# A change to a kernel

A Trainium2 kernel in raw Bass. Each change is traced through the code before it is run; then its result is given, and at the end why.

## The inputs

From the reference program:

~~~python
D_MODEL = 1024
BATCH = 1
SEQ = 256
DEPTH = 2
EPS = 1e-6
MIX_DIM = D_MODEL
CONV_DIM = MIX_DIM // 2
CONV_GROUPS = 8
CONV_K = 3
LSTM_HEADS = 4
LSTM_DIM = MIX_DIM - CONV_DIM
LSTM_DH = LSTM_DIM // LSTM_HEADS
CHUNK = 128
OFF_XIN = 0
OFF_B = OFF_XIN + CONV_DIM
OFF_C = OFF_B + CONV_DIM
OFF_Q = OFF_C + CONV_DIM
OFF_K = OFF_Q + LSTM_DIM
OFF_V = OFF_K + LSTM_DIM
OFF_O = OFF_V + LSTM_DIM
OFF_IF = OFF_O + LSTM_DIM
IN_COLS = OFF_IF + 2 * LSTM_HEADS
N_MEM = 256
X_HEADS = 4
X_DH = D_MODEL // X_HEADS
P_HEADS = 8
N_KEYS = 128
N_EXPERTS = N_KEYS * N_KEYS
P_QDIM = 256
P_HALF = P_QDIM // 2
TOPK = 16
PEER_BLOCK = 128
kernel_name = 'hybrid_conv_mlstm_peer_block'
_drawn_inputs = setup_inputs
def setup_inputs(seed: int = 0) -> dict:
    key = jax.random.key(seed)
    ks = jax.random.split(key, 24)
    def nrm(k, shape, scale):
        return jax.random.normal(k, shape, jnp.float32) * scale
    x = nrm(ks[0], (BATCH, SEQ, D_MODEL), 1.0)
    mem = nrm(ks[1], (BATCH, N_MEM, D_MODEL), 1.0)
    g_mix = 1.0 + nrm(ks[2], (DEPTH, D_MODEL), 0.02)
    w_in = nrm(ks[3], (DEPTH, D_MODEL, IN_COLS), D_MODEL ** -0.5)
    b_i = nrm(ks[4], (DEPTH, LSTM_HEADS), 0.1)
    b_f = 3.0 + nrm(ks[5], (DEPTH, LSTM_HEADS), 0.1)
    b_if = jnp.concatenate([b_i, b_f], axis=-1)
    conv_w = nrm(ks[6], (DEPTH, CONV_K, CONV_DIM), CONV_K ** -0.5)
    conv_b = nrm(ks[7], (DEPTH, CONV_DIM), 0.02)
    g_head = 1.0 + nrm(ks[8], (DEPTH, LSTM_DIM), 0.02)
    w_out = nrm(ks[9], (DEPTH, MIX_DIM, D_MODEL), MIX_DIM ** -0.5)
    g_xattn = 1.0 + nrm(ks[10], (DEPTH, D_MODEL), 0.02)
    g_mem = 1.0 + nrm(ks[11], (DEPTH, D_MODEL), 0.02)
    w_xq = nrm(ks[12], (DEPTH, D_MODEL, D_MODEL), D_MODEL ** -0.5)
    w_xk = nrm(ks[13], (DEPTH, D_MODEL, D_MODEL), D_MODEL ** -0.5)
    w_xv = nrm(ks[14], (DEPTH, D_MODEL, D_MODEL), D_MODEL ** -0.5)
    w_xo = nrm(ks[15], (DEPTH, D_MODEL, D_MODEL), D_MODEL ** -0.5)
    g_ffn = 1.0 + nrm(ks[16], (DEPTH, D_MODEL), 0.02)
    w_pq = nrm(ks[17], (DEPTH, D_MODEL, P_HEADS * P_QDIM), D_MODEL ** -0.5)
    sub_keys = nrm(ks[18], (DEPTH, P_HEADS, 2, N_KEYS, P_HALF), P_HALF ** -0.5)
    u_experts = nrm(ks[19], (DEPTH, N_EXPERTS, D_MODEL), D_MODEL ** -0.5)
    v_experts = nrm(ks[20], (DEPTH, N_EXPERTS, D_MODEL), 0.25)
    g_final = 1.0 + nrm(ks[21], (D_MODEL,), 0.02)
    return {'x': x, 'mem': mem, 'g_mix': g_mix, 'w_in': w_in, 'b_if': b_if, 'conv_w': conv_w,
            'conv_b': conv_b, 'g_head': g_head, 'w_out': w_out, 'g_xattn': g_xattn, 'g_mem': g_mem,
            'w_xq': w_xq, 'w_xk': w_xk, 'w_xv': w_xv, 'w_xo': w_xo, 'g_ffn': g_ffn, 'w_pq': w_pq,
            'sub_keys': sub_keys, 'u_experts': u_experts, 'v_experts': v_experts, 'g_final': g_final}
def setup_inputs(seed=0):
    import zlib
    import numpy as np
    out = dict(_drawn_inputs(seed))
    spreads = {}
    factors = {'g_xattn': 7.31, 'g_mem': 5.779, 'g_final': 7.542, 'g_ffn': 3.146}
    for name, (base, spread) in spreads.items():
        noise = np.random.default_rng([zlib.crc32(name.encode()), seed]).standard_normal(out[name].shape)
        drawn = base * np.exp(spread * noise) if base else spread * noise
        out[name] = __import__('jax').numpy.asarray(drawn.astype(out[name].dtype))
    for name, factor in factors.items():
        out[name] = (out[name] * factor).astype(out[name].dtype)
    return out
~~~

## The kernel

This version passes the check below. Parts that the changes do not touch are left out, as marked.

~~~python
from contextlib import ExitStack
import concourse.bass as bass
from concourse import mybir
FP32 = mybir.dt.float32
F32R = mybir.dt.float32r
U32 = mybir.dt.uint32
ALU = mybir.AluOpType
ACT = mybir.ActivationFunctionType
AX = mybir.AxisListType
ds = bass.ds
P = 128
D = 1024
KB = D // P
T = 256
TB = T // P
NMEM = 256
DEPTH = 2
EPS = 1e-6
LH = 4
LSTM_SCALE = 128 ** -0.5
XH = 4
X_SCALE = 256 ** -0.5
# ... lines 23 to 27 left out
IN_SLABS, K_SLABS, OUT_SLABS, Q_SLABS, XV_SLABS, XO_SLABS, PQ_SLABS = 28, 8, 8, 8, 8, 8, 16
# ... lines 29 to 34 left out
XV_AT = Q_AT + Q_SLABS
XO_AT = XV_AT + XV_SLABS
PQ_AT = XO_AT + XO_SLABS
U_AT = PQ_AT + PQ_SLABS
V_AT = U_AT + U_SLABS
SLABS = V_AT + V_SLABS
Z_Q, Z_K, Z_V, Z_O, Z_B, Z_U, Z_C = range(0, IN_SLABS, 4)
Z_ORDER = (12, 16, 20, 24, 0, 8, 4)
RING = 4
# ... lines 44 to 49 left out
G_MIX, G_MEM, G_XATTN, G_FFN = 0, 8, 16, 24
G_HEAD, CONV_W, CONV_B, B_IF, W_IF = 32, 36, 48, 52, 60
N_PARAM = W_IF + KB * 8
USE_MIX, USE_MEM, USE_Y, USE_XATTN, USE_AO, USE_FFN, USES = range(7)
XN_INDEX = {USE_MIX: 0, USE_MEM: 1, USE_Y: 2, USE_XATTN: 3, USE_FFN: 4}
XN_USES = len(XN_INDEX)
PRE_MIX, PRE_FFN = 0, 1
X_PARTS = 4
CHUNKED = 2 * KB
NORM_MIX, NORM_MEM, NORM_XATTN, NORM_FFN, NORMS = range(5)
# ... lines 60 to 68 stand in the diff
        self.eng, self.sem, self.n = eng, sem, 0
    def mark(self, ins):
        ins.then_inc(self.sem, 1)
        self.n += 1
    def join(self):
        self.eng.wait_ge(self.sem, self.n)
    def link(self, ins):
        self.mark(ins)
        self.join()
    def restart(self):
        self.join()
        self.eng.sem_clear(self.sem)
        self.n = 0
def trunk(nc, x, mem, slabs, params, sub_keys, out):
    ctx = ExitStack()
    with ctx:
# ... lines 85 to 101 left out
        xT = sb("xT", [P, KB, T])
        act_at = top[0]
        act_hi = sb("act_hi", [P, KB, T], F32R)
        act_lo = sb("act_lo", [P, KB, T], F32R)
        hot_col = at("hot_col", act_at, [P, RING, 4, P])
        y_nat = [at(f"y_nat{b}", act_at + (2 * b + 1) * RING * T * 4, [P, 2, 512]) for b in range(TB)]
        hot_row = at("hot_row", act_at + RING * 4 * P * 4, [P, RING, 4, P])
        ident = sb("ident", [P, P])
        eps = sb("eps", [P, 1])
        ones = sb("ones", [P, P])
        tri = sb("tri", [P, P])
        iota = sb("iota", [P, P])
        par = sb("par", [P, N_PARAM])
        wif_hi = sb("wif_hi", [P, KB, 8], F32R)
        wif_lo = sb("wif_lo", [P, KB, 8], F32R)
        rowT = sb("rowT", [P, T])
        colT = sb("colT", [P, T])
        gateT = sb("gateT", [P, T])
        ngateT = sb("ngateT", [P, T])
# ... lines 121 to 133 left out
        v_mem = tmp("v_mem", 24, [P, 2, D])
# ... lines 135 to 155 left out
        rstd = tmp("rstd", 102, [P, T])
# ... lines 157 to 159 left out
        sq = tmp("sq", 104, [P, KB, T])
        xn = tmp("xn", 112, [P, KB, T])
        skT = tmp("skT", 120, [P, SETS, NKEYS])
        qT = tmp("qT", 32, [P, KB, T])
        prob = tmp("prob", 40, [P, 2 * XH, NMEM])
        probT = tmp("probT", 48, [P, 2, XH, T])
        rmax = tmp("rmax", 97, [P, 8])
        nmax = tmp("nmax", 97.25, [P, 8])
        rsum = tmp("rsum", 97.5, [P, 8])
        rinv = tmp("rinv", 97.75, [P, 8])
# ... lines 170 to 188 left out
        ps = ctx.enter_context(nc.psum_tensor("ps", [P, 8, 512], FP32))
        def pair(b0, n):
            return ps[:, b0:b0 + n // 2, :].rearrange("p b (i t) -> p (b i) t", i=2)
        def sem(name):
            return ctx.enter_context(nc.semaphore(name))
        raw_loaded = [sem(f"raw_loaded{j}") for j in range(RING)]
        hi_ready, lo_ready, slab_done = sem("hi_ready"), sem("lo_ready"), sem("slab_done")
        act_evac, dve_evac = sem("act_evac"), sem("dve_evac")
        x_loaded, x_ffn, par_loaded = sem("x_loaded"), sem("x_ffn"), sem("par_loaded")
        mem_loaded, keys_loaded, out_stored = sem("mem_loaded"), sem("keys_loaded"), sem("out_stored")
        consts, const_step, pool_step = sem("consts"), sem("const_step"), sem("pool_step")
        sq_ready, ms_ready, xn_ready = sem("sq_ready"), sem("ms_ready"), sem("xn_ready")
        root_ready, hroot_ready, d2_ready = sem("root_ready"), sem("hroot_ready"), sem("d2_ready")
        act_hi_ready, act_ready = sem("act_hi_ready"), sem("act_ready")
        wif_hi_ready, wif_ready, gates_mm = sem("wif_hi_ready"), sem("wif_ready"), sem("gates_mm")
        nf_ready, lnf_ready, ls_ready = sem("nf_ready"), sem("lnf_ready"), sem("ls_ready")
        cum_ready, r_ready, rows_mm = sem("cum_ready"), sem("r_ready"), sem("rows_mm")
        eb_ready, e_ready, bc_mm, pre_hi_ready = sem("eb_ready"), sem("e_ready"), sem("bc_mm"), sem("pre_hi_ready")
# ... lines 207 to 213 stand in the diff
        xs_mm, nmax_ready, exp_ready, prob_ready = sem("xs_mm"), sem("nmax_ready"), sem("exp_ready"), sem("prob_ready")
        pt_mm, pt_dve, pt_act, xo_mm = sem("pt_mm"), sem("pt_dve"), sem("pt_act"), sem("xo_mm")
        sc_mm, sc_evac, fin_ready, gexp_ready = sem("sc_mm"), sem("sc_evac"), sem("fin_ready"), sem("gexp_ready")
        keys_read, decoded, ret_mm, cols_ready = sem("keys_read"), sem("decoded"), sem("ret_mm"), sem("cols_ready")
        hot_act_ready, y_ready, y_act_ready, y_mm = sem("hot_act_ready"), sem("y_ready"), sem("y_act_ready"), sem("y_mm")
        hot_col_ready, hot_row_ready, gate_mm = sem("hot_col_ready"), sem("hot_row_ready"), sem("gate_mm")
        gated_ready, ga_hi_ready, ga_ready = sem("gated_ready"), sem("ga_hi_ready"), sem("ga_ready")
        settled = sem("settled")
        act_step, dve_step, out_ready = sem("act_step"), sem("dve_step"), sem("out_ready")
        def settle(eng):
            eng.sem_inc(settled, 1)
        block = ctx.enter_context(nc.Block())
        @block.sync
        def _(sp):
            def load(j, slab):
                sp.dma_start(raw[:, j, :], slab).then_inc(raw_loaded[j], 16)
            sp.dma_start(xT[:], x).then_inc(x_loaded, 16)
            for j in range(RING):
                load(j, slabs[j])
            with sp.Fori(1, DEPTH * SLABS // RING) as g:
                for j in range(RING):
                    sp.wait_ge(lo_ready, g * RING + (j - RING + 1))
                    load(j, slabs[ds(g * RING + j, 1)].rearrange("o p f -> (o p) f"))
# ... lines 237 to 245 stand in the diff
            nc.gpsimd.memset(ones[:], 1.0).then_inc(const_step, 1)
            nc.gpsimd.memset(eps[:], EPS).then_inc(consts, 1)
            pool.wait_ge(const_step, 2)
            nc.gpsimd.affine_select(out=ident[:], in_=ident[:], compare_op=ALU.not_equal, fill=1.0,
                                    base=0, pattern=[[-1, P]], channel_multiplier=1).then_inc(consts, 1)
            nc.gpsimd.affine_select(out=tri[:], in_=ones[:], compare_op=ALU.is_ge, fill=0.0,
                                    base=0, pattern=[[1, P]], channel_multiplier=-1).then_inc(consts, 1)
            nc.gpsimd.iota(iota[:], [[1, P]], base=0, channel_multiplier=0,
                           allow_small_or_imprecise_dtypes=True).then_inc(consts, 1)
            pool.dma_start(par[:], params[0]).then_inc(par_loaded, 16)
            def scale(dst, count, evacs, xns):
# ... lines 257 to 261 left out
            with pool.Fori(0, DEPTH) as layer:
                pool.wait_ge(x_ffn, layer * X_PARTS + X_PARTS)
# ... lines 264 to 266 left out
                pool.wait_ge(slab_done, layer * SLABS + XO_AT)
                pool.dma_start(skT[:], sub_keys[ds(layer, 1)].rearrange("o p s k -> (o p) s k")).then_inc(keys_loaded, 16)
                scale(qpT, RING, layer * ACT_EVS + PQ_EV + RING + RING, layer * (2 * XN_USES) + 2 * XN_INDEX[USE_FFN] + 1)
                pool.wait_ge(act_ready, (layer + 1) * (2 * USES))
                settle(pool)
                pool.dma_start(par[:], params[ds(layer + 1, 1)].rearrange("o p f -> (o p) f")).then_inc(par_loaded, 16)
                pool.wait_ge(cols_ready, layer + 1)
                pool.wait_ge(slab_done, layer * SLABS + V_AT)
                settle(pool)
# ... lines 276 to 289 stand in the diff
            def turn(layer, at0, g, j, evac):
                act.wait_ge(slab_done, layer * SLABS + at0 + g * RING + j + 1)
                if evac is not None:
                    evac(j, g * RING + j).then_inc(act_evac, 1)
                act.wait_ge(raw_loaded[j], (layer * (SLABS // RING) + (at0 // RING + 2) + g) * 16)
                nc.scalar.activation(w_hi[:, j].rearrange("p k c -> p (k c)"), raw[:, j, :],
                                     ACT.Copy).then_inc(hi_ready, 1)
            def group(layer, at0, evac=None, slots=range(RING)):
                for j in slots:
                    turn(layer, at0, 0, j, evac)
            def section(layer, at0, slabs_n, evac=None):
                with act.Fori(0, slabs_n // RING) as g:
                    for j in range(RING):
                        turn(layer, at0, g, j, evac)
            def copy_to(dst, first=0):
# ... lines 305 to 313 stand in the diff
            def x_group(layer, at0, ev, pre=None):
                for n in range(KB):
                    act.wait_ge(dve_evac, layer * DVE_EVS + ev + RING + n + 1)
                    if pre is not None:
                        pre_part(n, pre)
                    nc.scalar.activation(sq[:, n, :], xT[:, n, :], ACT.Square, scale=D ** -0.5).then_inc(sq_chunk, 1)
                    turn(layer, at0 + n // RING * RING, 0, n % RING, None)
            def operand_hi(layer, use, free_at=None, dst=act_hi, order=(0, 1)):
                if free_at is not None:
                    act.wait_ge(slab_done, layer * SLABS + free_at)
                for i, half in enumerate(order):
                    act.wait_ge(xn_ready, layer * (2 * XN_USES) + 2 * XN_INDEX[use] + i + 1)
                    nc.scalar.activation(dst[:, 4 * half:4 * half + 4], xn[:, 4 * half:4 * half + 4],
                                         ACT.Copy).then_inc(act_hi_ready, 1)
            act.wait_ge(consts, 4)
            nc.scalar.sem_inc(act_evac, RING)
            for j in range(RING):
                act.wait_ge(raw_loaded[j], 16)
                nc.scalar.activation(w_hi[:, j].rearrange("p k c -> p (k c)"), raw[:, j, :],
                                     ACT.Copy).then_inc(hi_ready, 1)
            with act.Fori(0, DEPTH) as layer:
                act.wait_ge(par_loaded, layer * 16 + 16)
                for k in range(KB):
                    if k % 2 == 0:
                        act.wait_ge(x_ffn, layer * X_PARTS + k // 2 + 1)
                    pre_part(k, G_MIX)
                squares(xT)
                nc.scalar.activation(wif_hi[:].rearrange("p k c -> p (k c)"), par[:, W_IF:W_IF + KB * 8],
                                     ACT.Copy).then_inc(wif_hi_ready, 1)
# ... lines 343 to 349 left out
                nc.scalar.activation(ef[:], ef[:], ACT.Ln, bias=1.0).then_inc(lnf_ready, 1)
# ... lines 351 to 359 left out
                nc.scalar.activation(e_row[:], e_row[:], ACT.Exp, scale=-1.0).then_inc(e_ready, 1)
                group(layer, Z_O, copy_to(zT, Z_O), (0, 1))
                act.wait_ge(arg_ready, layer + 1)
                nc.scalar.activation(arg[:], arg[:], ACT.Exp, scale=-1.0).then_inc(dw_ready, 1)
                group(layer, Z_O, copy_to(zT, Z_O), (2, 3))
                act.wait_ge(v_tr, layer + 1)
                nc.scalar.activation(v_nat[:].rearrange("p b h c -> p (b h c)"),
                                     ps[:, 4:6, :].rearrange("p b c -> p (b c)"), ACT.Copy).then_inc(v_nat_ready, 1)
# ... lines 368 to 372 left out
                nc.scalar.activation(d2[:].rearrange("p i b h -> p (i b h)"), ps[:, 6, 0:16], ACT.Square,
                                     scale=EPS ** 0.5).then_inc(d2_ready, 1)
                act.wait_ge(hl_ready, layer + 1)
                nc.scalar.activation(hsq[:], hl[:], ACT.Square).then_inc(hsq_ready, 1)
                group(layer, Z_C, copy_to(zT, Z_C), (0, 1))
                act.wait_ge(v2_ready, layer + 1)
                nc.scalar.activation(hroot[:], d2[:, 0], ACT.Sqrt).then_inc(hroot_ready, 1)
                group(layer, Z_C, copy_to(zT, Z_C), (2, 3))
                group(layer, K1_AT, copy_to(kT), (0, 1))
                operand_hi(layer, USE_Y, K1_AT, order=(1, 0))
                group(layer, K1_AT, copy_to(kT), (2, 3))
                x_group(layer, OUT_AT, 0)
                roots(layer * NORMS + NORM_XATTN + 1)
# ... lines 386 to 403 stand in the diff
                                         ACT.Copy).then_inc(act_hi_ready, 1)
                x_group(layer, XO_AT, OUT_SLABS, G_FFN)
                roots(layer * NORMS + NORM_FFN + 1, rstd_pre)
                group(layer, PQ_AT, copy_to(qpT), (0, 1))
# ... lines 408 to 410 left out
                def gelu_to(first):
                    return lambda j, n: nc.scalar.activation(gated[:, ds(n + first, 1), :], ps[:, j:j + 1, 0:T], ACT.Gelu)
                def scores_out(b, dst):
                    act.wait_ge(sc_mm, layer * TB + b + 1)
                    nc.scalar.activation(dst[:].rearrange("p n k -> p (n k)"),
                                         ps[:, 4:8, :].rearrange("p b c -> p (b c)"), ACT.Copy).then_inc(sc_evac, 1)
# ... lines 417 to 420 left out
                act.wait_ge(keys_read, layer + 1)
                section(layer, U_AT + KEYS_READ, RING, gelu_to(KEYS_READ))
                act.wait_ge(fin_ready, layer + 1)
                nc.scalar.activation(g_exp[:], g_exp[:], ACT.Exp).then_inc(gexp_ready, 1)
# ... lines 425 to 455 stand in the diff
                    gated_hi(j, slice(j, j + 1))
                with act.Fori(0, V_SLABS // RING - 1) as g:
                    for j in range(RING):
                        act.wait_ge(slab_done, layer * SLABS + V_AT + g * RING + j + 1)
                        act.wait_ge(raw_loaded[j], (layer * (SLABS // RING) + (V_AT // RING + 2) + g) * 16)
                        nc.scalar.activation(w_hi[:, j].rearrange("p k c -> p (k c)"), raw[:, j, :],
                                             ACT.Copy).then_inc(hi_ready, 1)
                        gated_hi(j, ds(g * RING + RING + j, 1))
                for half in range(2):
                    if half == 0:
                        act.wait_ge(y_done, layer * 3 + 2)
                    else:
                        act.wait_ge(slab_done, layer * SLABS + SLABS)
                    nc.scalar.activation(y_nat[1][:, half, :], ps[:, 2 + half, :], ACT.Copy).then_inc(y_act_ready, 1)
                for j in range(RING):
                    act.wait_ge(slab_done, layer * SLABS + SLABS - RING + j + 1)
# ... lines 472 to 480 stand in the diff
            def lo_part(layer, at0, g, j):
                dve.wait_ge(hi_ready, layer * SLABS + at0 + g * RING + j + 1)
                nc.vector.tensor_tensor(w_lo[:, j].rearrange("p k c -> p (k c)"), raw[:, j, :],
                                        w_hi[:, j].rearrange("p k c -> p (k c)").bitcast(FP32),
                                        ALU.subtract).then_inc(lo_ready, 1)
            def group(layer, at0, slots=range(RING)):
                for j in slots:
                    lo_part(layer, at0 + RING, 0, j)
            def pre_rest(layer, use, k, g_col):
                dve.wait_ge(pre_hi_ready, layer * (2 * KB) + use * KB + k + 1)
                nc.vector.scalar_tensor_tensor(pre_lo[:, k, :], xT[:, k, :], par[:, g_col + k:g_col + k + 1],
                                               pre_hi[:, k, :].bitcast(FP32), ALU.mult, ALU.subtract).then_inc(pre_ready, 1)
            def x_group(layer, at0, pre=None):
                for n in range(KB):
                    dve.wait_ge(slab_done, layer * SLABS + at0 + n + 1)
                    add_to_x(n % RING, n).then_inc(dve_evac, 1)
                    if pre is not None:
                        pre_rest(layer, PRE_FFN, n, pre)
                    lo_part(layer, at0 + RING + n // RING * RING, 0, n % RING)
            def section(layer, at0, slabs_n, evac=None):
                with dve.Fori(0, slabs_n // RING) as g:
                    for j in range(RING):
                        if evac is not None:
                            dve.wait_ge(slab_done, layer * SLABS + at0 + g * RING + j + 1)
# ... lines 505 to 508 left out
            def norm(src, g_col, norm_count, half_done, rstd=rstd):
                dve.wait_ge(root_ready, norm_count)
                step.link(nc.vector.reciprocal(rstd[:], rstd[:]))
                for half in range(2):
                    for k in range(4 * half, 4 * half + 4):
                        last = nc.vector.scalar_tensor_tensor(xn[:, k, :], src[:, k, :], g_col[:, k:k + 1], rstd[:],
                                                              ALU.mult, ALU.mult)
                    half_done(last)
            def operand_lo(layer, use, hi=act_hi, lo=act_lo, order=(0, 1)):
                for i, half in enumerate(order):
                    h = slice(4 * half, 4 * half + 4)
                    dve.wait_ge(act_hi_ready, layer * (2 * USES) + 2 * use + i + 1)
                    nc.vector.tensor_tensor(lo[:, h], pair(4 + 2 * half, 4) if use == USE_AO else xn[:, h],
                                            hi[:, h].bitcast(FP32), ALU.subtract).then_inc(act_ready, 1)
            def to_xn(ins):
                ins.then_inc(xn_ready, 1)
# ... lines 525 to 533 left out
            with dve.Fori(0, DEPTH) as layer:
# ... lines 535 to 590 left out
                nc.vector.tensor_tensor(hl[:], pair(4, 4), o_sig[:], ALU.mult).then_inc(hl_ready, 1)
# ... lines 592 to 597 left out
                nc.vector.scalar_tensor_tensor(d2[:, 0], ps[:, 7, 0:8].rearrange("p (b h) -> p b h", b=TB), 1.0 / P, d2[:, 0],
                                               ALU.mult, ALU.add).then_inc(v2_ready, 1)
# ... lines 600 to 606 left out
                nc.vector.tensor_tensor(hsq[:].rearrange("p h (b t) -> p h b t", b=TB),
                                        ident[:].unsqueeze(1).unsqueeze(1).to_broadcast([P, LH, TB, P]),
                                        hroot[:].rearrange("p b h -> p h b").unsqueeze(3).to_broadcast([P, LH, TB, P]),
                                        ALU.mult).then_inc(diag_ready, 1)
# ... lines 611 to 623 left out
                nc.vector.tensor_tensor(xn[:, 0:4, :], conv[:], zT[:, Z_C:Z_C + 4, :], ALU.mult).then_inc(xn_ready, 1)
                group(layer, K1_AT, (0, 1))
                operand_lo(layer, USE_Y, order=(1, 0))
                group(layer, K1_AT, (2, 3))
                x_group(layer, OUT_AT)
                norm(xT, par[:, G_XATTN:G_XATTN + 8], layer * NORMS + NORM_XATTN + 1, to_xn)
# ... lines 630 to 648 stand in the diff
                group(layer, PQ_AT, (0, 1))
                operand_lo(layer, USE_FFN)
                group(layer, PQ_AT, (2, 3))
                section(layer, PQ_AT + RING, PQ_SLABS - RING)
# ... lines 653 to 732 left out
                nc.vector.tensor_tensor(g_exp[:], g_exp[:], g_sum[:].unsqueeze(2).to_broadcast([P, TB * PH, TOPK]),
                                        ALU.mult).then_inc(decoded, 1)
# ... lines 735 to 737 left out
                step.mark(nc.vector.tensor_copy(rowT[:], ps[:, 4, 0:T]))
                step.mark(nc.vector.tensor_copy(gateT[:], ps[:, 5, 0:T]))
                step.mark(nc.vector.tensor_scalar(ngateT[:], ps[:, 5, 0:T], -1.0, None, ALU.mult))
                nc.vector.tensor_copy(colT[:], ps[:, 4, T:2 * T]).then_inc(cols_ready, 1)
                section(layer, U_AT + RETRIEVED, U_SLABS - RETRIEVED)
# ... lines 743 to 752 stand in the diff
                    g4 = gated[:, :, ds(n * 4, 4)].rearrange("p i t -> p t i")
                    return nc.vector.tensor_tensor(g4, g4, ps[:, 4 + s, :].rearrange("p (t i) -> p t i", t=4), ALU.mult)
                dve.wait_ge(slab_done, layer * SLABS + V_AT)
                hot(0, 0)
# ... lines 757 to 759 left out
                with dve.Fori(0, GROUPS // RING - 1) as g:
# ... lines 761 to 779 left out
                for half in range(2):
                    dve.wait_ge(y_done, layer * 3 + 2 * half + 1)
                    nc.vector.tensor_copy(y_nat[0][:, half, :], ps[:, half, :]).then_inc(y_ready, 1)
                for m in range(X_PARTS):
                    dve.wait_ge(y_mm, layer * 2 + m // 2 + 1)
                    nc.vector.tensor_tensor(xT[:, 2 * m:2 * m + 2, :], xT[:, 2 * m:2 * m + 2, :],
                                            pair(4, 8)[:, 2 * m:2 * m + 2, :], ALU.add).then_inc(x_ffn, 1)
                for j in range(RING):
# ... lines 788 to 796 stand in the diff
            def slab_product(j, hi, lo, before=None):
                for k in range(KB):
                    if before is not None:
                        before(k)
                    for i, (w, a) in enumerate(((w_hi, hi), (w_lo, hi), (w_hi, lo))):
                        last = nc.tensor.matmul(ps[:, j, 0:T], w[:, j, k, :], a[:, k, :],
                                                start=(k == 0 and i == 0), stop=(k == KB - 1 and i == 2))
                last.then_inc(slab_done, 1)
            def project(layer, at0, slabs_n, evac, ev_at, ev_per_layer):
                settle(pe)
                with pe.Fori(0, slabs_n // RING) as g:
                    for j in range(RING):
                        pe.wait_ge(lo_ready, layer * SLABS + at0 + g * RING + j + 1)
                        pe.wait_ge(evac, layer * ev_per_layer + ev_at + g * RING + j + 1)
                        slab_product(j, act_hi, act_lo)
            def group(layer, at0, ev_at, hi=act_hi, lo=act_lo, slots=range(RING), before=None):
                for j in slots:
                    pe.wait_ge(lo_ready, layer * SLABS + at0 + j + 1)
                    pe.wait_ge(act_evac, layer * ACT_EVS + ev_at + j + 1)
                    slab_product(j, hi, lo, before if j == 0 else None)
            def mean_square(sq_count):
                pe.wait_ge(sq_ready, sq_count)
# ... lines 819 to 834 stand in the diff
                pe.wait_ge(act_ready, layer * (2 * USES) + 2 * use + 2)
            nc.tensor.sem_inc(gate_mm, RING)
            pe.wait_ge(consts, 4)
            with pe.Fori(0, DEPTH) as layer:
# ... lines 839 to 841 left out
                mean_square(layer * WHOLE + 1)
# ... lines 843 to 857 left out
                nc.tensor.matmul(ps[:, 6, 4:8], ones[:], ls[:, 0, :], start=False, stop=True).then_inc(cum_ready, 1)
# ... lines 859 to 866 left out
                pe.wait_ge(root_ready, layer * NORMS + NORM_MEM + 1)
# ... lines 868 to 914 left out
                pe.wait_ge(act_ready, layer * (2 * USES) + 2 * USE_MEM + 2)
# ... lines 916 to 919 left out
                chunk(layer, 0, KB - 1)
                pe.wait_ge(dve_evac, layer * DVE_EVS + OUT_SLABS + RING)
                group(layer, K2_AT, K_EV + 4, mem_hi, mem_lo)
                operand(layer, USE_XATTN)
                project(layer, Q_AT, Q_SLABS, act_evac, Q_EV, ACT_EVS)
                pe.wait_ge(act_evac, layer * ACT_EVS + PQ_EV + RING)
                for b in range(TB):
                    for h in range(XH):
# ... lines 928 to 946 stand in the diff
                            last = nc.tensor.transpose(pair(4 + 2 * mb, 4)[:, h, b * P:(b + 1) * P],
                                                       prob[:, b * XH + h, mb * P:(mb + 1) * P], ident[:])
# ... lines 949 to 966 stand in the diff
                        chunk(layer, OUT_SLABS, KB - 1)
                    pe.wait_ge(pre_ready, layer * (2 * KB) + PRE_FFN * KB + k + 1)
                group(layer, PQ_AT, PQ_EV, pre_hi, pre_lo, before=pre_chunk)
                operand(layer, USE_FFN)
# ... lines 971 to 985 left out
                for i, src in enumerate((row_f[:], col_f[:], g_exp[:].rearrange("p c k -> p (c k)"))):
                    for b in range(TB):
                        last = nc.tensor.transpose(ps[:, 4 + i // 2, (i % 2) * T + b * P:(i % 2) * T + (b + 1) * P],
                                                   src[:, b * P:(b + 1) * P], ident[:])
                last.then_inc(ret_mm, 1)
                project(layer, U_AT + RETRIEVED, U_SLABS - RETRIEVED, act_evac, U_EV + RETRIEVED, ACT_EVS)
# ... lines 992 to 1000 stand in the diff
                        last.then_inc(gate_mm, 1)
                def expert_out(n, j, first=False, final=False):
                    pe.wait_ge(lo_ready, layer * SLABS + V_AT + n + 1)
                    pe.wait_ge(ga_ready, layer * V_SLABS + n + 1)
                    for half in range(2):
                        for b in range(TB):
                            for i, (w, a) in enumerate(PARTS):
                                last = nc.tensor.matmul(ps[:, 2 * b + half, :], a[:, j, b * P:(b + 1) * P],
# ... lines 1009 to 1012 left out
                    last.then_inc(slab_done, 1)
# ... lines 1014 to 1021 left out
                for half in range(2):
                    for b in range(TB):
                        pe.wait_ge((y_ready, y_act_ready)[b], layer * 2 + half + 1)
                        for c in range(4):
# ... lines 1026 to 1032 stand in the diff
    import concourse.bacc as bacc
    from concourse.bass_utils import run_bass_kernel_spmd
    def col(a):
        return np.asarray(a).reshape(DEPTH, -1, P).transpose(0, 2, 1)
    def slab(w):
        w = np.asarray(w)
        return w.reshape(DEPTH, KB, P, -1, P).transpose(0, 3, 2, 1, 4).reshape(DEPTH, -1, P, D)
    w_in = np.asarray(w_in)
    cols = IN_SLABS * P
# ... lines 1042 to 1069 left out
~~~

## The check

Each version is built for the chip and then run in the instruction-level simulator with its race detector on. The run must end, and the outputs must be finite and agree with the reference within bounds. A version can fail by a data race, a semaphore race, a deadlock, NaN or inf, wrong values, a read of memory that it has not written, or a refusal by the build. The simulator fills memory that was never written with NaN and refuses most reads of bytes that still belong to an earlier tile. The race detector takes semaphore waits and drains, with what follows from them, as order. Queue order serves between TensorE's matmuls and transposes, except in the row-tile case below; on another engine it does not order a compute instruction's write after an earlier compute instruction's read, whatever the distance. It also counts as data races, when nothing orders them, two engines on one PSUM bank and 32-partition quadrant, reads included; two matmuls from different row tiles of one tiling mode into one bank and quadrant; and two Pool instructions in which different Q7 cores both read or both write the same 16 partitions, the cores being counted from each operand's start partition. A wait on an engine's compute instruction covers its earlier compute instructions. Most reads of SBUF or PSUM bytes last written under another tensor's name are refused, padding included.

## Change 1, to the kernel above

~~~diff
--- before.py
+++ after.py
@@ -60,9 +60,7 @@
 WHOLE = 2
 KEYS_READ = 64
 RETRIEVED = 88
-POOL_COLS = (range(0, 2), range(2, 4), range(0, 3), range(2, 4))
-ACT_COLS = (range(2, 4), range(0, 2), range(3, 4), range(0, 2))
-ROWS_DVE = (3, 3, 3, 4)
+ACT_SLOTS, POOL_SLOTS = (0, 2), (1, 3)
 GROUPS = T // 4
 class Steps:
     def __init__(self, eng, sem):
@@ -207,7 +205,7 @@
         pre_ready, scaled, y_done = sem("pre_ready"), sem("scaled"), sem("y_done")
         v2_ready, diag_ready, hr_mm = sem("v2_ready"), sem("diag_ready"), sem("hr_mm")
         v_tr, v_nat_ready = sem("v_tr"), sem("v_nat_ready")
-        vmem_act, vmem_dve, sq_chunk = sem("vmem_act"), sem("vmem_dve"), sem("sq_chunk")
+        vmem_mm, vmem_act, vmem_dve, sq_chunk = sem("vmem_mm"), sem("vmem_act"), sem("vmem_dve"), sem("sq_chunk")
         o_ready, qk_mm, arg_ready, dw_ready = sem("o_ready"), sem("qk_mm"), sem("arg_ready"), sem("dw_ready")
         s_ready, nd_mm, hl_ready, hsq_ready, hms_mm = (sem("s_ready"), sem("nd_mm"), sem("hl_ready"),
                                                       sem("hsq_ready"), sem("hms_mm"))
@@ -237,9 +235,10 @@
             for j in range(RING):
                 sp.wait_ge(lo_ready, DEPTH * SLABS - RING + j + 1)
                 load(j, slabs[j])
-            sp.wait_ge(out_ready, 1)
-            sp.dma_start(out, xn[:]).then_inc(out_stored, 16)
-            sp.wait_ge(out_stored, 16)
+            for half in range(2):
+                sp.wait_ge(out_ready, half + 1)
+                sp.dma_start(out[:, 4 * half:4 * half + 4, :], xn[:, 4 * half:4 * half + 4, :]).then_inc(out_stored, 16)
+            sp.wait_ge(out_stored, 32)
         @block.gpsimd
         def _(pool):
             nc.gpsimd.memset(ident[:], 0.0).then_inc(const_step, 1)
@@ -276,14 +275,14 @@
                 with pool.Fori(0, GROUPS // RING) as g:
                     nc.gpsimd.tensor_copy(cols16[:], colT[:, ds(g * (4 * RING), 4 * RING)]).then_inc(pool_step, 1)
                     pool.wait_ge(pool_step, layer * (GROUPS // RING) + g + 1)
-                    for s in range(RING):
+                    for s in POOL_SLOTS:
                         pool.wait_ge(gate_mm, layer * GROUPS + g * RING + s + 1)
                         settle(pool)
-                        for i in POOL_COLS[s]:
+                        for i in range(4):
                             last = nc.gpsimd.tensor_scalar(hot_col[:, s, i, :], iota[:],
                                                            cols16[:, 4 * s + i:4 * s + i + 1], None, ALU.is_equal)
                         last.then_inc(hot_col_ready, 1)
-                    pool.wait_ge(hot_col_ready, layer * GROUPS + g * RING + RING)
+                    pool.wait_ge(hot_col_ready, layer * (GROUPS // 2) + g * 2 + 2)
         @block.scalar
         def _(act):
             step = Steps(act, act_step)
@@ -305,9 +304,9 @@
                 return lambda j, n: nc.scalar.activation(dst[:, ds(n + first, 1), :], ps[:, j:j + 1, 0:T], ACT.Copy)
             def squares(src):
                 nc.scalar.activation(sq[:], src[:], ACT.Square, scale=D ** -0.5).then_inc(sq_ready, 1)
-            def roots(count, dst=rstd):
+            def roots(count, dst=rstd, bank=7):
                 act.wait_ge(ms_ready, count)
-                nc.scalar.activation(dst[:], ps[:, 7, 0:T], ACT.Sqrt, bias=eps[:]).then_inc(root_ready, 1)
+                nc.scalar.activation(dst[:], ps[:, bank, 0:T], ACT.Sqrt, bias=eps[:]).then_inc(root_ready, 1)
             def pre_part(k, g_col):
                 nc.scalar.activation(pre_hi[:, k, :], xT[:, k, :], ACT.Copy,
                                      scale=par[:, g_col + k:g_col + k + 1]).then_inc(pre_hi_ready, 1)
@@ -386,18 +385,20 @@
                 operand_hi(layer, USE_XATTN, K2_AT)
                 group(layer, K2_AT, copy_to(kT, 4))
                 section(layer, Q_AT, Q_SLABS, copy_to(qT))
-                act.wait_ge(nmax_ready, layer + 1)
-                for i in range(2 * XH):
-                    last = nc.scalar.activation(prob[:, i, :], pair(4, 8)[:, i, :], ACT.Exp, bias=nmax[:, i:i + 1],
-                                                scale=X_SCALE, accum_out=rsum[:, i:i + 1])
-                last.then_inc(exp_ready, 1)
+                for b in range(TB):
+                    act.wait_ge(nmax_ready, layer * TB + b + 1)
+                    for i in range(b * XH, (b + 1) * XH):
+                        last = nc.scalar.activation(prob[:, i, :], pair(4, 8)[:, i, :], ACT.Exp, bias=nmax[:, i:i + 1],
+                                                    scale=X_SCALE, accum_out=rsum[:, i:i + 1])
+                    last.then_inc(exp_ready, 1)
                 group(layer, XV_AT)
                 act.wait_ge(pt_mm, layer + 1)
                 nc.scalar.activation(probT[:, 1], pair(6, 4), ACT.Copy).then_inc(pt_act, 1)
                 group(layer, XV_AT + RING)
-                act.wait_ge(slab_done, layer * SLABS + XO_AT)
-                nc.scalar.activation(v_mem[:, 1, :], ps[:, 2:4, :].rearrange("p b c -> p (b c)"),
-                                     ACT.Copy).then_inc(vmem_act, 1)
+                for half in range(2):
+                    act.wait_ge(*((vmem_mm, layer + 1), (slab_done, layer * SLABS + XO_AT))[half])
+                    nc.scalar.activation(v_mem[:, 1, half * 512:half * 512 + 512], ps[:, 2 + half, :],
+                                         ACT.Copy).then_inc(vmem_act, 1)
                 for half in range(2):
                     act.wait_ge(xo_mm, layer * 2 + half + 1)
                     nc.scalar.activation(act_hi[:, 4 * half:4 * half + 4], pair(4 + 2 * half, 4),
@@ -425,31 +426,23 @@
                 section(layer, U_AT + KEYS_READ + RING, RETRIEVED - KEYS_READ - RING, gelu_to(KEYS_READ + RING))
                 act.wait_ge(ret_mm, layer + 1)
                 section(layer, U_AT + RETRIEVED, U_SLABS - RETRIEVED, gelu_to(RETRIEVED))
-                flat_col = hot_col[:].rearrange("p s i c -> p (s i) c")
                 def gated_hi(j, n):
                     nc.scalar.activation(act_hi[:, j:j + 1, :], gated[:, n, :], ACT.Copy).then_inc(ga_hi_ready, 1)
                 act.wait_ge(cols_ready, layer + 1)
                 settle(act)
                 with act.Fori(0, GROUPS // RING) as g:
-                    for s in range(0, RING, 2):
-                        act.wait_ge(gate_mm, layer * GROUPS + g * RING + s + 2)
+                    for s in ACT_SLOTS:
+                        act.wait_ge(gate_mm, layer * GROUPS + g * RING + s + 1)
                         settle(act)
-                        for q in (s, s + 1):
-                            for i in ACT_COLS[q]:
-                                last = nc.scalar.activation(hot_col[:, q, i, :], iota[:], ACT.Abs, scale=-1.0,
-                                                            bias=colT[:, ds(g * (4 * RING) + 4 * q + i, 1)])
-                            for i in range(ROWS_DVE[q], 4):
-                                last = nc.scalar.activation(hot_row[:, q, i, :], iota[:], ACT.Abs, scale=-1.0,
-                                                            bias=rowT[:, ds(g * (4 * RING) + 4 * q + i, 1)])
+                        tokens = [ds(g * (4 * RING) + 4 * s + i, 1) for i in range(4)]
+                        for i, token in enumerate(tokens):
+                            last = nc.scalar.activation(hot_col[:, s, i, :], iota[:], ACT.Abs, scale=-1.0,
+                                                        bias=colT[:, token])
                         step.link(last)
-                        cols = flat_col[:, 4 * s + ACT_COLS[s].start:4 * (s + 1) + ACT_COLS[s + 1].stop, :]
-                        last = nc.scalar.activation(cols, cols, ACT.Relu, scale=-1.0, bias=ones[:, 0:1])
-                        for q in (s, s + 1):
-                            for i in range(ROWS_DVE[q], 4):
-                                token = ds(g * (4 * RING) + 4 * q + i, 1)
-                                last = nc.scalar.activation(hot_row[:, q, i, :], hot_row[:, q, i, :], ACT.Relu,
-                                                            scale=ngateT[:, token], bias=gateT[:, token])
-                        last.then_inc(hot_act_ready, 2)
+                        for i, token in enumerate(tokens):
+                            last = nc.scalar.activation(hot_col[:, s, i, :], hot_col[:, s, i, :], ACT.Relu,
+                                                        scale=ngateT[:, token], bias=gateT[:, token])
+                        last.then_inc(hot_act_ready, 1)
                     step.restart()
                 act.wait_ge(gated_ready, layer + 1)
                 for j in range(RING):
@@ -472,9 +465,11 @@
                     act.wait_ge(raw_loaded[j], (layer + 1) * (SLABS // RING * 16) + 16)
                     nc.scalar.activation(w_hi[:, j].rearrange("p k c -> p (k c)"), raw[:, j, :],
                                          ACT.Copy).then_inc(hi_ready, 1)
-            act.wait_ge(x_ffn, DEPTH * X_PARTS + X_PARTS)
-            squares(xT)
-            roots(DEPTH * NORMS + 1)
+            for k in range(KB):
+                if k % 2 == 0:
+                    act.wait_ge(x_ffn, DEPTH * X_PARTS + k // 2 + 1)
+                nc.scalar.activation(sq[:, k, :], xT[:, k, :], ACT.Square, scale=D ** -0.5).then_inc(sq_chunk, 1)
+            roots(DEPTH * NORMS + 1, bank=0)
         @block.vector
         def _(dve):
             step = Steps(dve, dve_step)
@@ -630,19 +625,23 @@
                 operand_lo(layer, USE_XATTN)
                 group(layer, K2_AT)
                 section(layer, Q_AT, Q_SLABS)
-                dve.wait_ge(xs_mm, layer + 1)
-                step.link(nc.vector.tensor_reduce(rmax[:], pair(4, 8), AX.X, ALU.max))
-                nc.vector.tensor_scalar(nmax[:], rmax[:], -X_SCALE, None, ALU.mult).then_inc(nmax_ready, 1)
-                dve.wait_ge(exp_ready, layer + 1)
-                step.link(nc.vector.reciprocal(rinv[:], rsum[:]))
-                nc.vector.tensor_tensor(prob[:], prob[:], rinv[:].unsqueeze(2).to_broadcast([P, 2 * XH, NMEM]),
-                                        ALU.mult).then_inc(prob_ready, 1)
+                blocks = [slice(b * XH, (b + 1) * XH) for b in range(TB)]
+                for b, h in enumerate(blocks):
+                    dve.wait_ge(xs_mm, layer * TB + b + 1)
+                    step.link(nc.vector.tensor_reduce(rmax[:, h], pair(4, 8)[:, h], AX.X, ALU.max))
+                    nc.vector.tensor_scalar(nmax[:, h], rmax[:, h], -X_SCALE, None, ALU.mult).then_inc(nmax_ready, 1)
+                for b, h in enumerate(blocks):
+                    dve.wait_ge(exp_ready, layer * TB + b + 1)
+                    step.link(nc.vector.reciprocal(rinv[:, h], rsum[:, h]))
+                    nc.vector.tensor_tensor(prob[:, h], prob[:, h], rinv[:, h].unsqueeze(2).to_broadcast([P, XH, NMEM]),
+                                            ALU.mult).then_inc(prob_ready, 1)
                 group(layer, XV_AT)
                 dve.wait_ge(pt_mm, layer + 1)
                 nc.vector.tensor_copy(probT[:, 0], pair(4, 4)).then_inc(pt_dve, 1)
                 group(layer, XV_AT + RING)
-                dve.wait_ge(slab_done, layer * SLABS + XO_AT)
-                nc.vector.tensor_copy(v_mem[:, 0, :], ps[:, 0:2, :].rearrange("p b c -> p (b c)")).then_inc(vmem_dve, 1)
+                for half in range(2):
+                    dve.wait_ge(*((vmem_mm, layer + 1), (slab_done, layer * SLABS + XO_AT))[half])
+                    nc.vector.tensor_copy(v_mem[:, 0, half * 512:half * 512 + 512], ps[:, half, :]).then_inc(vmem_dve, 1)
                 operand_lo(layer, USE_AO)
                 x_group(layer, XO_AT, G_FFN)
                 norm(xT, par[:, G_FFN:G_FFN + 8], layer * NORMS + NORM_FFN + 1, to_xn, rstd_pre)
@@ -743,10 +742,15 @@
                 step.join()
                 def hot(n, s):
                     dve.wait_ge(gate_mm, layer * GROUPS + n + 1)
-                    for i in range(ROWS_DVE[s]):
-                        t = n * 4 + i
-                        last = nc.vector.tensor_scalar(hot_row[:, s, i, :], iota[:], rowT[:, ds(t, 1)],
-                                                       gateT[:, ds(t, 1)], ALU.is_equal, ALU.mult)
+                    if s in ACT_SLOTS:
+                        last = nc.vector.tensor_tensor(hot_row[:, s], iota[:].unsqueeze(1).to_broadcast([P, 4, P]),
+                                                       rowT[:, ds(n * 4, 4)].unsqueeze(2).to_broadcast([P, 4, P]),
+                                                       ALU.is_equal)
+                    else:
+                        for i in range(4):
+                            t = n * 4 + i
+                            last = nc.vector.tensor_scalar(hot_row[:, s, i, :], iota[:], rowT[:, ds(t, 1)],
+                                                           gateT[:, ds(t, 1)], ALU.is_equal, ALU.mult)
                     last.then_inc(hot_row_ready, 1)
                 def gate(n, s, final=False):
                     dve.wait_ge(gate_mm, layer * GROUPS + n + 1 + RING)
@@ -788,9 +792,7 @@
                     lo_part(layer, SLABS, 0, j)
                 step.restart()
             dve.wait_ge(par_loaded, DEPTH * 16 + 16)
-            norm(xT, par[:, G_MIX:G_MIX + 8], DEPTH * NORMS + 1, step.mark)
-            step.join()
-            nc.vector.sem_inc(out_ready, 1)
+            norm(xT, par[:, G_MIX:G_MIX + 8], DEPTH * NORMS + 1, lambda ins: ins.then_inc(out_ready, 1))
         @block.tensor
         def _(pe):
             PARTS = ((w_hi, act_hi), (w_lo, act_hi), (w_hi, act_lo))
@@ -819,16 +821,16 @@
                 for k in range(KB):
                     last = nc.tensor.matmul(ps[:, 7, 0:T], ones[:], sq[:, k, :], start=(k == 0), stop=(k == KB - 1))
                 last.then_inc(ms_ready, 1)
-            def chunk(layer, ev_at, k):
+            def chunk(layer, ev_at, k, bank=7):
                 pe.wait_ge(sq_chunk, layer * CHUNKED + ev_at + k + 1)
-                last = nc.tensor.matmul(ps[:, 7, 0:T], ones[:], sq[:, k, :], start=(k == 0), stop=(k == KB - 1))
+                last = nc.tensor.matmul(ps[:, bank, 0:T], ones[:], sq[:, k, :], start=(k == 0), stop=(k == KB - 1))
                 if k == KB - 1:
                     last.then_inc(ms_ready, 1)
-            def x_group(layer, at0, ev_at):
+            def x_group(layer, at0, ev_at, before=None):
                 for n in range(KB):
                     pe.wait_ge(lo_ready, layer * SLABS + at0 + n + 1)
                     pe.wait_ge(dve_evac, layer * DVE_EVS + ev_at + n + 1)
-                    slab_product(n % RING, act_hi, act_lo)
+                    slab_product(n % RING, act_hi, act_lo, before if n == 0 else None)
                     if n:
                         chunk(layer, ev_at, n - 1)
             def operand(layer, use):
@@ -928,19 +930,21 @@
                         for c in range(2):
                             last = nc.tensor.matmul(pair(4, 8)[:, b * XH + h, :], qT[:, 2 * h + c, b * P:(b + 1) * P],
                                                     kT[:, 2 * h + c, :], start=(c == 0), stop=(c == 1))
-                last.then_inc(xs_mm, 1)
+                    last.then_inc(xs_mm, 1)
                 def memory_values(n):
                     pe.wait_ge(lo_ready, layer * SLABS + XV_AT + n + 1)
-                    for b in range(2):
-                        for half in range(2):
+                    for half in range(2):
+                        for b in range(2):
                             for i, (w, a) in enumerate(((w_hi, mem_hi), (w_lo, mem_hi), (w_hi, mem_lo))):
                                 last = nc.tensor.matmul(ps[:, 2 * b + half, :], a[:, n, b * P:(b + 1) * P],
                                                         w[:, n % RING, 4 * half:4 * half + 4, :].rearrange("p k c -> p (k c)"),
                                                         start=(n == 0 and i == 0), stop=(n == KB - 1 and i == 2))
+                        if n == KB - 1 and half == 0:
+                            last.then_inc(vmem_mm, 1)
                     last.then_inc(slab_done, 1)
                 for n in range(4):
                     memory_values(n)
-                pe.wait_ge(prob_ready, layer + 1)
+                pe.wait_ge(prob_ready, layer * TB + TB)
                 for mb in range(2):
                     for h in range(XH):
                         for b in range(TB):
@@ -949,18 +953,20 @@
                 last.then_inc(pt_mm, 1)
                 for n in range(4, KB):
                     memory_values(n)
-                pe.wait_ge(vmem_dve, layer + 1)
-                pe.wait_ge(vmem_act, layer + 1)
                 pe.wait_ge(pt_dve, layer + 1)
                 pe.wait_ge(pt_act, layer + 1)
                 for half in range(2):
+                    pe.wait_ge(vmem_dve, layer * 2 + half + 1)
+                    pe.wait_ge(vmem_act, layer * 2 + half + 1)
                     for c in range(4 * half, 4 * half + 4):
                         for mb in range(2):
                             last = nc.tensor.matmul(pair(4, 8)[:, c, :], v_mem[:, mb, c * P:(c + 1) * P],
                                                     probT[:, mb, c // 2, :], start=(mb == 0), stop=(mb == 1))
                     last.then_inc(xo_mm, 1)
-                operand(layer, USE_AO)
-                x_group(layer, XO_AT, OUT_SLABS)
+                def ao_half(k):
+                    if k % 4 == 0:
+                        pe.wait_ge(act_ready, layer * (2 * USES) + 2 * USE_AO + k // 4 + 1)
+                x_group(layer, XO_AT, OUT_SLABS, ao_half)
                 pe.wait_ge(dve_evac, (layer + 1) * DVE_EVS + RING)
                 def pre_chunk(k):
                     if k == KB - 1:
@@ -992,9 +998,9 @@
                 with pe.Fori(0, GROUPS // RING) as g:
                     for s in range(RING):
                         n = g * RING + s
-                        pe.wait_ge(hot_col_ready, layer * GROUPS + n + 1)
+                        pe.wait_ge(hot_act_ready if s in ACT_SLOTS else hot_col_ready,
+                                   layer * (GROUPS // 2) + g * 2 + s // 2 + 1)
                         pe.wait_ge(hot_row_ready, layer * GROUPS + n + 1)
-                        pe.wait_ge(hot_act_ready, layer * GROUPS + n + 1)
                         for i in range(4):
                             last = nc.tensor.matmul(ps[:, 4 + s, i * P:(i + 1) * P], hot_col[:, s, i, :],
                                                     hot_row[:, s, i, :], start=True, stop=True)
@@ -1026,7 +1032,8 @@
                             last = nc.tensor.transpose(pair(4, 8)[:, 4 * half + c, b * P:(b + 1) * P],
                                                        y_nat[b][:, half, c * P:(c + 1) * P], ident[:])
                     last.then_inc(y_mm, 1)
-            mean_square(DEPTH * WHOLE + 1)
+            for k in range(KB):
+                chunk(DEPTH, 0, k, bank=0)
 def kernel(x, mem, g_mix, w_in, b_if, conv_w, conv_b, g_head, w_out, g_xattn, g_mem,
            w_xq, w_xk, w_xv, w_xo, g_ffn, w_pq, sub_keys, u_experts, v_experts, g_final):
     import numpy as np
~~~

### Trace

1. Hunks, in order.
 - Constants: the column/row splits are replaced by `ACT_SLOTS, POOL_SLOTS = (0, 2), (1, 3)`.
 - `vmem_mm` semaphore added.
 - SP: `out` stored as two halves, `out_ready` 1 and 2, `out_stored` 32.
 - Pool: builds `hot_col` for slots 1, 3 only; two `hot_col_ready` per trip.
 - ACT: `roots` takes a bank. Exp goes block by block. `v_mem` copies are halved. `hot_col` slots 0, 2 carry the gate. The final squares go by chunk into `sq_chunk`.
 - DVE: max, reciprocal and multiply are split by block; `v_mem` halves; ungated `hot_row` in slots 0, 2; the final norm increments `out_ready`.
 - PE: `chunk` takes a bank, `x_group` a `before`; `xs_mm` per block; loops of `memory_values` swapped; waits per half; new hot waits; final chunks in bank 0.

2. SP output. `norm` calls `half_done` once per half, now `lambda ins: ins.then_inc(out_ready, 1)` on the last of four writes to `xn`. A wait on a compute instruction covers the engine's earlier compute instructions, so value 1 covers `xn[:, 0:4]` and value 2 covers `xn[:, 4:8]`. The DMA of half 0 reads bytes that the second half does not write. Two DMAs give 32, the only value waited for. The slice of `out` needs the three dims that `xn[:]` already matched; its declaration is left out.

3. Hot counts. `GROUPS` is 64, so there are 16 trips and 32 increments per layer on each of `hot_col_ready` and `hot_act_ready`. PE waits for `layer * 32 + g * 2 + s // 2 + 1`: at layer 0, g=0, slots 0 and 2 ask `hot_act_ready` for 1 and 2, slots 1 and 3 ask `hot_col_ready` for 1 and 2. At g=7 they ask 15 and 16, at g=15, 31 and 32; layer 1 starts at 33. Pool's own wait `g * 2 + 2` matches its second increment, so `cols16` is not overwritten before the reads end.

4. Is a slot free when rewritten? PE starts with `sem_inc(gate_mm, RING)`, so `gate_mm >= n + 1` means group n-4 has been multiplied. ACT waits g*4+s+1 for s=0, 2, Pool the same for s=1, 3, DVE n+1 in `hot`. Slot 2 at g=1 is n=6, waiting for 7, which is group 2 done. That closes the WAR on `hot_col` and `hot_row`, per slot. ACT no longer writes `hot_row`, and DVE now fills all four rows.

5. First trip over the overlaid bytes: `hot_col` lies on `act_hi`. Could PE still be reading `act_hi` for U slabs? ACT's preceding `section` waits through `turn` for `slab_done` of the last U slab, Pool waits `layer * SLABS + V_AT`, and DVE waits the same before `hot(0, 0)`. Ordered.

6. Values of the hot product. Slots 0, 2: Abs gives |col - c|, then `Relu` with `scale=ngateT`, `bias=gateT` gives relu(gate - gate*|d|): gate at d=0, exactly 0 at d=1, 0 beyond since softmax gates are not negative. The row operand is plain equality. Slots 1, 3: plain Pool column, row times gate. Each product has the gate once. Abs is linked before the in-place Relu by `step.link(last)`; two links per trip, then `step.restart()`, as many as before. `gateT` and `ngateT` are written on DVE before the `colT` copy whose `cols_ready` ACT waits for. The next layer's writes to them come after DVE has waited through `gate_mm`, which followed `hot_act_ready`.

7. New DVE operand: `iota` broadcast over 4 against `rowT[:, ds(n * 4, 4)]` broadcast over 128, into [P, 4, P]. All SBUF, fp32, partition 0, so one quadrant and none of the hang cases of the Trainium skill's vector page. The slot passed by the loop body lies in lines left out.

8. Attention, banks. `pair(4, 8)` index b*4+h lies in bank 4+(b*4+h)//2: block 0 in banks 4, 5, block 1 in 6, 7. With `xs_mm` at 1, DVE reduces 4, 5 while PE writes 6, 7. ACT exponentiates 4, 5 only after `nmax_ready` 1, which follows DVE's reduce of those banks, while DVE reduces 6, 7. Block 1 waits for `nmax_ready` 2. No two engines share a bank, which the Trainium skill's PSUM page makes the criterion.

9. Attention, SBUF. DVE multiplies `prob[:, 0:4]` after `exp_ready` 1 while ACT writes `prob[:, 4:8]` and `rsum[:, 4:8]`: disjoint bytes. Each reciprocal is linked. PE transposes wait `prob_ready` at `layer * TB + TB`, which implies `exp_ready` 2, so ACT no longer reads banks 4 to 7. Could the earlier exp of block 0 hit bytes PE still reads? `qT` is at 32 to 40 KiB, `prob` at 40 to 48. The address of `kT` is left out, so that pair rests on an unseen line; nothing printed shows an overlap.

10. `memory_values`, half outer. Bank 2*b+half keeps its own accumulation, first matmul at n=0, i=0 and last at n=7, i=2, so the swap clears no other group's bits. `vmem_mm` fires on the last half-0 matmul of n=7: banks 0 and 2 are final, PE goes on in 1 and 3. DVE copies bank 0, ACT bank 2; half 1 waits `slab_done` XO_AT. In fact `group(layer, XV_AT + RING)` already made ACT wait `slab_done` XO_AT at j=3, and DVE follows by `hi_ready`, so both copies come after all slabs anyway. The `*(...)[half]` unpacks one (semaphore, value) pair.

11. `xo`: `vmem_dve` and `vmem_act` now rise by two per layer, waits `layer * 2 + half + 1`. Half 0 reads `v_mem` columns 0 to 511, c=0 to 3: exactly the first copies. Bank reuse is covered by `pt_dve` and `pt_act`.

12. `ao_half`: at slab 0, k=0 waits `act_ready` 2*USE_AO+1 and k=4 waits +2; DVE increments once per half after `act_hi_ready`, so `act_hi` and `act_lo` 0 to 3 are complete first. Slab 0 writes bank 0, whose copies PE awaited with both vmem counts. The first write to bank 7 is `chunk` after slab 1, later than the +2 wait that ends DVE's reads of 6, 7. No cycle: the half-1 operand needs only `xo_mm` 2, already issued.

13. Final norm. After both layers `x_ffn` passes DEPTH*4+1 to +4 as DVE finishes `xT` pairs; ACT squares k after DEPTH*4+k//2+1. `sq_chunk` gets 16 per layer from two `x_group`s, so the base is DEPTH*CHUNKED=32 and PE waits 33 to 40. Only k=7 increments `ms_ready`, giving DEPTH*NORMS+1.
 Could a chunk collide with DVE still adding from banks 4 to 7? It goes to bank 0. Bank 0's last reader is DVE's `y_nat[0]` copy, and PE waited for `y_ready` before the transposes that precede the chunks. Then `roots(..., bank=0)` reads after `ms_ready`. Earlier readers of the bytes under `sq` are reached by the chain from `ga_ready`, `y_done`, `y_ready` and `y_mm` to `x_ffn`; PE reads of the old `sq` ended before an earlier `ms_ready`.

14. Weighing. As far as the printed lines show, the counts and banks close. The riskiest new access is the bank 0 accumulation beside DVE's last additions, closed by `pe.wait_ge((y_ready, y_act_ready)[b], layer * 2 + half + 1)`; next is the early exp into `prob` against the unseen address of `kT`. No fault is established, so a pass is expected.

Verdict before the run: it passes the check (chance of passing: 86 in 100).

### Result

The version passed the check.

## Why change 1 passed

A near version failed with a data race:

~~~text
PsumBankConflict: PSUM bank conflict (core 0): PE WRITE(ps) and the earlier DVE READ(ps) both use PSUM bank 7, partitions 0-31, and nothing orders them: the earlier instruction is DVE instruction #2222 and engine PE is only synchronized with DVE instructions through #2219.
Prior Instruction I-3432 : DVE TensorTensor wait:S[y_mm]>=R[DVE_tmp_2120] out=[dt.float32@xT_52_set+1536:[[2048, 128], [1, 512]]] in=[dt.float32@xT_52_set+1536:[[2048, 128], [1, 512]], dt.float32@ps_set+3584:[[4096, 128], [1, 512]]] op=AluOpType.add  update:S[x_ffn]++1
[cut]
~~~

From that version to this one:

~~~diff
--- before.py
+++ after.py
@@ -305,7 +305,7 @@
             def squares(src):
                 nc.scalar.activation(sq[:], src[:], ACT.Square, scale=D ** -0.5).then_inc(sq_ready, 1)
-            def roots(count, dst=rstd):
+            def roots(count, dst=rstd, bank=7):
                 act.wait_ge(ms_ready, count)
-                nc.scalar.activation(dst[:], ps[:, 7, 0:T], ACT.Sqrt, bias=eps[:]).then_inc(root_ready, 1)
+                nc.scalar.activation(dst[:], ps[:, bank, 0:T], ACT.Sqrt, bias=eps[:]).then_inc(root_ready, 1)
             def pre_part(k, g_col):
                 nc.scalar.activation(pre_hi[:, k, :], xT[:, k, :], ACT.Copy,
@@ -470,5 +470,5 @@
                     act.wait_ge(x_ffn, DEPTH * X_PARTS + k // 2 + 1)
                 nc.scalar.activation(sq[:, k, :], xT[:, k, :], ACT.Square, scale=D ** -0.5).then_inc(sq_chunk, 1)
-            roots(DEPTH * NORMS + 1)
+            roots(DEPTH * NORMS + 1, bank=0)
         @block.vector
         def _(dve):
@@ -822,7 +822,7 @@
                     last = nc.tensor.matmul(ps[:, 7, 0:T], ones[:], sq[:, k, :], start=(k == 0), stop=(k == KB - 1))
                 last.then_inc(ms_ready, 1)
-            def chunk(layer, ev_at, k):
+            def chunk(layer, ev_at, k, bank=7):
                 pe.wait_ge(sq_chunk, layer * CHUNKED + ev_at + k + 1)
-                last = nc.tensor.matmul(ps[:, 7, 0:T], ones[:], sq[:, k, :], start=(k == 0), stop=(k == KB - 1))
+                last = nc.tensor.matmul(ps[:, bank, 0:T], ones[:], sq[:, k, :], start=(k == 0), stop=(k == KB - 1))
                 if k == KB - 1:
                     last.then_inc(ms_ready, 1)
@@ -1034,5 +1034,5 @@
                     last.then_inc(y_mm, 1)
             for k in range(KB):
-                chunk(DEPTH, 0, k)
+                chunk(DEPTH, 0, k, bank=0)
 def kernel(x, mem, g_mix, w_in, b_if, conv_w, conv_b, g_head, w_out, g_xattn, g_mem,
            w_xq, w_xk, w_xv, w_xo, g_ffn, w_pq, sub_keys, u_experts, v_experts, g_final):
~~~

The easiest place to break is the final mean square. It used to start only after `act.wait_ge(x_ffn, DEPTH * X_PARTS + X_PARTS)`, so all four DVE additions from banks 4 to 7 were over, and `mean_square` could use bank 7 safely. Now ACT squares chunk 0 after `DEPTH * X_PARTS + k // 2 + 1`, the first addition only, and PE multiplies it at once. What keeps that right is `chunk(DEPTH, 0, k, bank=0)`. The additions read `pair(4, 8)[:, 2 * m:2 * m + 2, :]`, bank 4+m, never bank 0. Bank 0's last reader, the copy into `y_nat[0]`, is covered by PE's `y_ready` wait before the transposes. `roots(..., bank=0)` reads the same bank.

The near version left the chunks in bank 7. Its message fits: the earlier read is the `x_ffn` addition at `ps_set+3584`, which is 7 × 512, and at `xT` offset 1536, which is 6 × 256, so m=3. DVE #2222 is that one, and PE is ordered only through #2219, likely m=0, the one addition that chunk 0 waits for.

The rule that one bank and quadrant may not be touched by two unordered engines is in the PSUM skill page and in the message.

On a chip. No chip run of this version is shown, and a pass in the simulator leaves that open.

The trace in hindsight. Step 13 decided it: it asked whether a chunk could collide with DVE still adding from banks 4 to 7, and closed the question with bank 0 and the `y_ready` wait. Recounted: 16 trips and 32 increments per layer for each of `hot_col_ready` and `hot_act_ready`, `sq_chunk` 33 to 40, score block 0 in banks 4 and 5 and block 1 in 6 and 7. Step 9 left the address of `kT` open; step 13's chain for earlier users of the bytes under `sq`, and the slot argument in step 7, also lean on left-out lines. The pass settles these for the simulator only.

To carry over. When a reduction is started chunk by chunk on a wait that covers only the first part of another engine's PSUM reads, check that its output bank is none of those still to be read, and that the bank's own last reader is waited for.
